# A change to a kernel

A Trainium2 kernel in Tile. Each change is traced through the code before it is run; then its result is given, and at the end why.

## The inputs

From the reference program:

~~~python
D_MODEL = 1024
BATCH = 1
SEQ = 512
DEPTH = 2
BLOCK = 128
EPS = 1e-6
ROPE_BASE = 10000.0
MLA_HEADS = 8
MLA_NOPE = 64
MLA_ROPE = 32
MLA_V = 64
MLA_Q_RANK = 384
MLA_KV_RANK = 256
SB_HEADS = 8
SB_DIM = 64
RET_HEADS = 8
RET_DK = 64
RET_DV = 64
BRANCH_WIDTH = 512
N_BRANCH = 3
D_FF = 4 * D_MODEL
IN_SIZES = (MLA_Q_RANK, MLA_KV_RANK, MLA_ROPE,
            SB_HEADS * SB_DIM, SB_HEADS * SB_DIM, SB_HEADS * SB_DIM,
            RET_HEADS * RET_DK, RET_HEADS * RET_DK, RET_HEADS * RET_DV, RET_HEADS * RET_DV,
            N_BRANCH * D_MODEL)
D_IN = sum(IN_SIZES)
kernel_name = "hybrid_mla_stickbreak_retention_gated"
_drawn_inputs = setup_inputs
def setup_inputs(seed: int = 0) -> dict:
    key = jax.random.key(seed)
    ks = jax.random.split(key, 16)
    f32 = jnp.float32
    def dense(k, shape, fan_in):
        return jax.random.normal(k, shape, f32) * fan_in ** -0.5
    def gain(k, shape):
        return 1.0 + 0.02 * jax.random.normal(k, shape, f32)
    x = jax.random.normal(ks[0], (BATCH, SEQ, D_MODEL), f32)
    offset = jax.random.randint(ks[1], (BATCH, 1), 0, 1024, dtype=jnp.int32)
    positions = offset + jnp.arange(SEQ, dtype=jnp.int32)[None, :]
    return {
        "x": x,
        "positions": positions,
        "norm_mix_g": gain(ks[2], (DEPTH, D_MODEL)),
        "w_in": dense(ks[3], (DEPTH, D_MODEL, D_IN), D_MODEL),
        "mla_q_norm_g": gain(ks[4], (DEPTH, MLA_Q_RANK)),
        "mla_w_uq": dense(ks[5], (DEPTH, MLA_Q_RANK, MLA_HEADS * (MLA_NOPE + MLA_ROPE)), MLA_Q_RANK),
        "mla_kv_norm_g": gain(ks[6], (DEPTH, MLA_KV_RANK)),
        "mla_w_ukv": dense(ks[7], (DEPTH, MLA_KV_RANK, MLA_HEADS * (MLA_NOPE + MLA_V)), MLA_KV_RANK),
        "ret_norm_g": gain(ks[8], (DEPTH, RET_HEADS * RET_DV)),
        "w_branch": dense(ks[9], (DEPTH, N_BRANCH, BRANCH_WIDTH, D_MODEL), BRANCH_WIDTH),
        "w_out": dense(ks[10], (DEPTH, D_MODEL, D_MODEL), D_MODEL),
        "norm_mlp_g": gain(ks[11], (DEPTH, D_MODEL)),
        "w_up": dense(ks[12], (DEPTH, D_MODEL, D_FF), D_MODEL),
        "w_down": dense(ks[13], (DEPTH, D_FF, D_MODEL), D_FF),
        "final_norm_g": gain(ks[14], (D_MODEL,)),
    }
def setup_inputs(seed=0):
    import zlib
    import numpy as np
    out = dict(_drawn_inputs(seed))
    spreads = {}
    factors = {'mla_q_norm_g': 8.0, 'mla_kv_norm_g': 8.0, 'ret_norm_g': 7.434, 'final_norm_g': 2.861}
    for name, (base, spread) in spreads.items():
        noise = np.random.default_rng([zlib.crc32(name.encode()), seed]).standard_normal(out[name].shape)
        drawn = base * np.exp(spread * noise) if base else spread * noise
        out[name] = __import__('jax').numpy.asarray(drawn.astype(out[name].dtype))
    for name, factor in factors.items():
        out[name] = (out[name] * factor).astype(out[name].dtype)
    return out
~~~

## The kernel

This version passes the check below. Parts that the changes do not touch are left out, as marked.

~~~python
from collections import deque
from contextlib import ExitStack
import numpy as np
import concourse.bass as bass
import concourse.tile as tile
from concourse import mybir
from concourse._compat import with_exitstack
F32 = mybir.dt.float32
R = mybir.dt.float32r
I32 = mybir.dt.int32
AF = mybir.ActivationFunctionType
ALU = mybir.AluOpType
AX = mybir.AxisListType
P = 128
D = 1024
S = 512
DEPTH = 2
EPS = 1e-6
NT = S // P
KD = D // P
DFF = 4096
HEADS = 8
PAIRS = HEADS // 2
# ... lines 24 to 31 left out
K_ZETA = K_XI + PAIRS * P
K_CD = K_ZETA + HEADS
K_FREQ = K_CD + PAIRS
K_END = K_FREQ + 32
G_MIX, G_MLP, G_CQ, G_CKV, G_RET, G_FIN, G_END = 0, 16, 32, 38, 42, 50, 58
# ... lines 37 to 81 stand in the diff
            hi = self.his[s][:, : nk * w].rearrange("p (k c) -> p k c", c=w)
            lo = self.los[s][:, : nk * w].rearrange("p (k c) -> p k c", c=w)
            self.last = (nc.scalar.copy(hi, src).ins, nc.vector.tensor_sub(lo, src, hi.bitcast(F32)).ins)
        elif form == "kv":
            hi = self.his[s][:, : nk * w].rearrange("p (k c) -> p k c", c=w)
            lo = self.los[s][:, : nk * w].rearrange("p (k c) -> p k c", c=w)
            for k in range(nk):
                a = src[:, k].rearrange("p (h s d) -> p h s d", s=2, d=64)
                b = hi[:, k].rearrange("p (s h d) -> p h s d", s=2, d=64)
                nc.scalar.copy(b, a)
                nc.vector.tensor_sub(lo[:, k].rearrange("p (s h d) -> p h s d", s=2, d=64), a, b.bitcast(F32))
        else:
            w = 128
            hi = self.his[s][:, : nk * w].rearrange("p (k c) -> p k c", c=w)
            lo = self.los[s][:, : nk * w].rearrange("p (k c) -> p k c", c=w)
            if form == 0:
                parts = [(0, 0, 96), (96, 80, 16), (112, 64, 16)]
            else:
                parts = [(64, 0, 64), (0, 64, 32), (32, 80, 16), (48, 64, 16)]
            for dst, at, n in parts:
                nc.scalar.copy(hi[:, :, dst : dst + n], src[:, :, at : at + n])
            for dst, at, n in parts:
# ... lines 104 to 114 stand in the diff
    def take(self, n=1):
        while self.n_split < self.n_take + n:
            self.split()
        got = list(range(self.n_take, self.n_take + n))
        self.n_take += n
        self.pump()
        return got, [self.views[u] for u in got]
    def done(self, got):
        for u in got:
            del self.views[u]
            self.free.append(self.slot.pop(u))
@with_exitstack
def trunk_kernel(
# ... lines 128 to 138 left out
    w_down: bass.AP,
    consts: bass.AP,
    out: bass.AP,
):
    nc = tc.nc
    sb = ctx.enter_context(tc.tile_pool(name="sb", bufs=1))
    psum = ctx.enter_context(tc.tile_pool(name="psum", bufs=1, space=bass.MemoryType.PSUM))
# ... lines 146 to 152 stand in the diff
        i = slots.popleft()
        t = sb.tile([P, 512], dtype, name=f"slot{i}", tag=f"slot{i}")
        owner[id(t)] = (i, t)
        return t
    def get2():
        return get(R), get(R)
    def put(*ts):
        for t in ts:
# ... lines 161 to 168 stand in the diff
    W = Weights(nc, raws, his, los, ahead=2)
    zt = deque(psum.tile([P, 2, 512], F32, name=f"z{i}", tag=f"z{i}") for i in range(2))
    tt = deque(psum.tile([P, 512], F32, name=f"t{i}", tag=f"t{i}") for i in range(2))
    dt = deque(psum.tile([P, 512], F32, name=f"d{i}", tag=f"d{i}")[:, :] for i in range(2))
    spare = [z[:, e] for z in zt for e in range(2)]
    def rot(q):
        t = q.popleft()
        q.append(t)
        return t
    phase = {"set": None, "first": None, "all": []}
    order = mybir.DependencyInfo(mybir.DependencyClass.NoSync, mybir.DependencyReason.DATA)
    def use_set(name):
# ... lines 181 to 183 left out
        for i in phase["all"]:
            tc.add_manual_dep(pre, i.name, order, reason="table set")
        phase.update(set=name, first=pre, all=[])
    def table(out, in_, func, **kw):
        i = nc.scalar.activation(out, in_, func, **kw).ins
        tc.add_manual_dep(i, phase["first"].name, order, reason="table set")
# ... lines 190 to 196 stand in the diff
        later.append((clock["t"] + delay, fn))
    def run_later():
        while later and later[0][0] <= clock["t"]:
            later.popleft()[1]()
    def flush():
# ... lines 202 to 224 stand in the diff
            a = live[0]
            if a[3] is not None:
                if isinstance(a[3], str):
                    if a[3] not in ready:
                        return
# ... lines 230 to 233 left out
            except StopIteration:
                live.popleft()
                if live:
                    live[0][1] = max(live[0][1], clock["t"])
    def finish():
        flush()
        while live:
# ... lines 241 to 244 left out
    def drive(dense):
        for y in dense:
# ... lines 247 to 254 left out
            W.pump()
            advance()
    def planes(ap, k):
        return ap.rearrange("(k p) c -> p k c", p=P)
    def plan_T(ap, width=256):
        v = planes(ap, 0)
        nk, cols = v.shape[1], v.shape[2]
        for c in range(0, cols, width):
            w = min(width, cols - c)
            step = 1024 // nk
            W.chunk([(v[:, :, c : c + w], 0)], nk, w, [(0, nk, a, a + min(step, w - a), None) for a in range(0, w, step)])
    def plan_N(ap, width=256):
        v = planes(ap, 0)
        nk, cols = v.shape[1], v.shape[2]
        for c in range(0, cols, width):
            W.chunk([(v[:, :, c : c + width], 0)], nk, width, [(0, nk // 2, 0, width, None), (nk // 2, nk, 0, width, None)])
    def plan_wide(ap):
# ... lines 272 to 277 stand in the diff
            plan_T(wi[:, C_SBQ : C_SBQ + 256], 128 if l == 0 else 256)
            plan_T(wi[:, C_SBK : C_SBK + 256])
            plan_N(wi[:, C_SBV : C_SBV + 256])
            v = planes(wi[:, C_SBV + 256 : C_SBV + 512], 0)
            kp = planes(wi[:, C_KPE : C_KPE + 32], 0)
            W.chunk([(v[:, 0:6], 0), (kp[:, 0:6], 256)], 6, 288, [(0, 3, 0, 288, None), (3, 6, 0, 288, None)])
            W.chunk([(v[:, 6:8], 0), (kp[:, 6:8], 256)], 2, 288, [(0, 2, 0, 288, None)])
# ... lines 285 to 289 left out
            uq = planes(mla_w_uq[l], 0)
            ukv = planes(mla_w_ukv[l], 0)
            def plan_uq(h0):
                W.chunk([(uq[:, :, h0 * 96 : h0 * 96 + 384], 0)], 3, 384, [(0, 3, 96 * e, 96 * e + 96, e % 2) for e in range(4)])
            def plan_ukv(i):
                W.chunk([(ukv[:, :, i * 512 : i * 512 + 512], 0)], 2, 512, [(0, 2, 0, 512, "kv")])
# ... lines 296 to 299 left out
            def plan_gates(n):
                for m in range(0, KD, GATE_RUN[n]):
                    w = GATE_RUN[n] * P
                    plan_T(wi[:, C_GATE + n * D + m * P : C_GATE + n * D + m * P + w])
                    plan_T(w_branch[l, n][:, m * P : m * P + w])
            plan_gates(1)
            plan_wide(wi[:, C_RQ : C_RQ + 512])
            plan_wide(wi[:, C_RK : C_RK + 512])
            plan_gates(0)
            plan_gates(2)
# ... lines 310 to 316 stand in the diff
    causal = buf("causal", [P, P])
    decay = buf("decay", [P, 2, PAIRS * P])
    xi = buf("xi", [P, PAIRS, P])
    zeta = buf("zeta", [P, HEADS])
    cdec = buf("cdec", [P, PAIRS])
    freq = buf("freq", [P, 32])
    gain = buf("gain", [P, G_END])
    rhalf = buf("rhalf", [P, DEPTH * 4])
    ones = buf("ones", [P, 1])
    mhalf = buf("mhalf", [P, HEADS])
    cos = buf("cos", [P, NT, 32])
    sin = buf("sin", [P, NT, 32])
    base = buf("base", [P, NT, 64])
    rcos = buf("rcos", [P, NT, 32])
    rsin = buf("rsin", [P, NT, 32])
    rstd_b = buf("rstd_b", [P, S])
    rkv_b = buf("rkv_b", [P, S])
    small = deque(buf(f"small{i}", [P, HEADS]) for i in range(10))
# ... lines 335 to 341 left out
    def to_rstd(ms, n, width, power=-0.5):
        a = tiny()
        nc.vector.tensor_scalar(a[:, :width], ms, 1.0 / n, EPS, op0=ALU.mult, op1=ALU.add)
        r = tiny()
        nc.gpsimd.tensor_tensor(r[:, :width], a[:, :width], mhalf[:, :width], op=ALU.pow)
        return r
    def token_sums(parts, n=NT):
        ps = rot(tt)
        for t in range(n):
            for i, a in enumerate(parts):
                nc.tensor.matmul(
                    ps[:, t : t + 1], a[:, t * P : (t + 1) * P], ones, start=(i == 0), stop=(i == len(parts) - 1)
                )
        return ps[:, :n]
    def row_sums(ps, sq):
        nc.tensor.matmul(ps, ones.to_broadcast([P, P]), sq, start=True, stop=True)
    def spread_to(ps, r, n=NT):
# ... lines 359 to 362 left out
    def spread(r, dst):
        ps = rot(tt)
        spread_to(ps, r)
        nc.vector.tensor_copy(dst, ps)
    def split_to(hi, lo, src, g=None):
        if g is None:
            nc.scalar.copy(hi, src)
            nc.vector.tensor_sub(lo, src, hi.bitcast(F32))
        else:
            nc.scalar.activation(hi, src, AF.Copy, scale=g)
            nc.vector.scalar_tensor_tensor(lo, in0=src, scalar=g, in1=hi.bitcast(F32), op0=ALU.mult, op1=ALU.subtract)
# ... lines 374 to 393 left out
    X = [(xh[k], xl[k]) for k in range(KD)]
    class Later:
        def __init__(self, parts, n, cols=slice(0, S)):
# ... lines 397 to 403 left out
    def tile_T(xs, evac):
        got, [(hi, lo)] = W.take()
        ps = dense_psum()
        nk = len(xs)
        yield from mm_T(ps, [hi[:, k] for k in range(nk)], [lo[:, k] for k in range(nk)], xs)
        W.done(got)
        evacuate(ps, lambda: evac(ps))
    def tiles_N(n_units, evac):
        got, vs = W.take(n_units)
# ... lines 413 to 420 left out
    def tiles_wide(evac):
        units = []
        for half in range(2):
            ps = [None, None]
            for u in range(4):
                if half == 0:
                    units.append(W.take())
                got, [(hi, lo)] = units[u]
                for i in range(2):
                    t = 2 * half + i
                    tok = slice(t * P, (t + 1) * P)
                    if u == 0:
                        ps[i] = dense_psum()
                    for kk in range(2):
                        k = 2 * u + kk
                        h, o = X[k][0][:, tok], X[k][1][:, tok]
                        nc.tensor.matmul(ps[i], h, hi[:, kk], start=(k == 0), stop=False)
                        nc.tensor.matmul(ps[i], h, lo[:, kk], start=False, stop=False)
                        nc.tensor.matmul(ps[i], o, hi[:, kk], start=False, stop=(k == KD - 1))
                        yield 681
                    if u == 3:
# ... lines 442 to 460 stand in the diff
    def mask(z, i, m):
        d = z[:, :, i * P : (i + 1) * P]
        nc.vector.tensor_add(d, d, m.unsqueeze(1).to_broadcast([P, 2, P]))
    def transposed_A(i, a):
        for e in range(2):
            ps = rot(tt)
            for m in range(i + 1):
                j = m if e == 0 else i - m
                nc.tensor.transpose(ps[:, m * P : (m + 1) * P], a[:, e, j * P : (j + 1) * P], ident)
            put_A(i, e, ps)
    def weighted(p, v, put_y):
        ps = rot(tt)
        for j in range(NT):
            for e in range(2):
                h = 2 * p + e
                nc.tensor.matmul(
# ... lines 477 to 481 left out
                    skip_group_check=True,
                )
        put_y(ps)
    def pairs_pipeline(first, second, last, need):
        units = [(p, i) for p in range(PAIRS) for i in range(NT)]
        n = len(units) + 2
        held = {}
# ... lines 489 to 501 left out
    def stick_breaking(qT, kT, v, yb):
# ... lines 503 to 523 left out
        def last(p):
# ... lines 525 to 529 left out
        def need(p):
            return f"sb{p}"
        yield from pairs_pipeline(first, transposed_A, last, need)
    def latent(qT, kT, v, ya):
        def first(p, i):
# ... lines 535 to 542 left out
            nc.vector.tensor_reduce(m[:, 0:2], z[:, :, :N], axis=AX.X, op=ALU.max, negate=True)
# ... lines 544 to 547 left out
            nc.vector.reciprocal(r[:, 0:2], s[:, 0:2])
# ... lines 549 to 551 left out
        def last(p):
            for h in (2 * p, 2 * p + 1):
                put(qT.pop(h), kT.pop(h))
            ya[p] = get2()
            weighted(p, v, lambda ps: split_to(*ya[p], ps))
            if p == PAIRS - 1:
                put(*v)
        def need(p):
# ... lines 560 to 566 stand in the diff
        def tput(*ts):
            for t in ts:
                if id(t) in owner:
                    put(t)
                else:
                    temps.append(t)
        def transposes(t):
            c = st[t]
            c["q"], c["k"], c["x"] = tget(), tget(), tget()
            ps = rot(tt)
            for p in range(PAIRS):
                nc.tensor.transpose(ps[:, p * P : (p + 1) * P], rq[t][:, p * P : (p + 1) * P], ident)
            nc.scalar.copy(c["q"], ps)
            if t:
                nc.vector.tensor_mul(c["x"], ps, xi.rearrange("p a c -> p (a c)"))
            ps = rot(tt)
            for p in range(PAIRS):
                nc.tensor.transpose(ps[:, p * P : (p + 1) * P], rk[t][:, p * P : (p + 1) * P], ident)
# ... lines 585 to 605 left out
        def outputs(t):
# ... lines 607 to 620 left out
            if t < NT - 1:
# ... lines 622 to 632 left out
                for e in range(2):
# ... lines 634 to 637 left out
                    add = ps[r, :256].rearrange("p (a d) -> p a d", a=PAIRS)
# ... lines 639 to 683 left out
        for t in range(NT):
# ... lines 685 to 687 left out
            if t:
                steps.append((store, t - 1))
            steps.append((outputs, t))
            steps.append((norms, t))
        steps.append((store, NT - 1))
        states = [get(), get()]
# ... lines 694 to 696 left out
        for i, (step, t) in enumerate(steps):
            yield (i + 1) / len(steps)
            step(t)
        put(*states)
    def setup():
        plan()
        xs = [get() for _ in range(KD)]
        nc.scalar.dma_start(gain, gains)
        for k in range(KD):
# ... lines 706 to 712 stand in the diff
        nc.gpsimd.dma_start(freq, consts[:, K_FREQ : K_FREQ + 32])
        nc.gpsimd.dma_start(strict, consts[:, K_STRICT : K_STRICT + P])
        nc.gpsimd.dma_start(causal, consts[:, K_CAUSAL : K_CAUSAL + P])
        nc.gpsimd.dma_start(decay.rearrange("p e c -> p (e c)"), consts[:, K_DEC : K_DEC + 1024])
        nc.gpsimd.dma_start(xi.rearrange("p a c -> p (a c)"), consts[:, K_XI : K_XI + 512])
# ... lines 718 to 721 left out
        for k in range(KD):
            split_to(xh[k], xl[k], xs[k], gain[:, G_MIX + k : G_MIX + k + 1])
        nc.scalar.activation(rhalf, gain[:, G_RET : G_RET + 8], AF.Copy, scale=0.5)
        box = {}
        def stat_first():
            for k in range(KD):
                i = nc.scalar.activation(xs[k], xs[k], AF.Square).ins
                tc.add_manual_dep(i, W.last[0].name, order, reason="after the first products' operands")
# ... lines 730 to 733 left out
        def tables():
# ... lines 735 to 737 left out
            tc.add_manual_dep(i, W.last[1].name, order, reason="after the first products' operands")
# ... lines 739 to 748 left out
            parts = []
# ... lines 750 to 754 left out
            src = ang
            for c in parts:
                nc.vector.scalar_tensor_tensor(r, in0=n, scalar=-c, in1=src, op0=ALU.mult, op1=ALU.add)
                src = r
# ... lines 759 to 770 left out
    def layer(l, box):
        held = {}
        def token_scale():
            r = box.pop("next")
            keep = held["rstd"] = buf(f"rstd_{l}", [P, NT])
# ... lines 776 to 786 left out
        def put_q(p):
            def go(ps):
                f, a, b, la, lb = get(), get(R), get(R), get(R), get(R)
                nc.vector.scalar_tensor_tensor(f, in0=ps, scalar=0.125, in1=rstd_b, op0=ALU.mult, op1=ALU.mult)
                for t, lo, r, o in ((a, la, slice(0, 64), slice(64, 128)), (b, lb, slice(64, 128), slice(0, 64))):
                    nc.scalar.copy(t[r], f[r])
                    nc.vector.tensor_sub(lo[r], f[r], t[r].bitcast(F32))
                    nc.vector.tensor_sub(lo[o], f[r], t[r].bitcast(F32))
                    nc.scalar.copy(t[o], f[r])
                put(f)
                sq[p] = (a, b, la, lb)
            return go
        def put_k(p):
            def go(ps):
                f, a, b = get(), get(R), get(R)
                nc.vector.tensor_mul(f, ps, rstd_b)
                for t, r, o in ((a, slice(0, 64), slice(64, 128)), (b, slice(64, 128), slice(0, 64))):
                    nc.scalar.copy(t[r], f[r])
                    nc.vector.tensor_sub(t[o], f[r], t[r].bitcast(F32))
                put(f)
                sk[p] = (a, b)
                ready.add(f"sb{p}")
            return go
# ... lines 810 to 815 stand in the diff
            yield from tile_T(X, put_k(p))
        yield from tiles_N(2, lambda ps, t: scaled_copy(sv[t][:, 0:256], ps[:, 0:256], t))
        def put_v2(ps, t):
            scaled_copy(sv[t][:, 256:512], ps[:, 0:256], t)
            scaled_copy(kpe[:, t], ps[:, 256:288], t)
        yield from tiles_N(3, put_v2)
        krot = get()
        def rotate_kpe():
            x1, x2 = kpe[:, :, 0:16], kpe[:, :, 16:32]
            c, s = cos[:, :, ::2], sin[:, :, ::2]
            tmp = get()
# ... lines 827 to 842 left out
            def go():
                ps = rot(tt)
                for t in range(NT):
                    nc.tensor.transpose(ps[:, t * P : (t + 1) * P], tmp[:, t * P : (t + 1) * P], ident)
                nc.scalar.copy(krot, ps)
                put(tmp)
# ... lines 849 to 858 left out
        def put_c(i):
            q = i < 3
            def go(ps):
                raw = get()
                hi, lo = get2()
                g = G_CQ + l * 3 + i if q else G_CKV + l * 2 + i - 3
                split_to(hi, lo, ps, gain[:, g : g + 1])
                nc.scalar.activation(raw, ps, AF.Square)
                cs[i] = (hi, lo)
                key = "q" if q else "kv"
                if key not in ssum:
                    ssum[key] = raw
                else:
                    nc.vector.tensor_add(ssum[key], ssum[key], raw)
                    put(raw)
                if i in (2, 4):
                    defer(lambda: stat_c(key, 384 if q else 256), 1500)
            return go
        tabs = {}
        def stat_c(key, n):
# ... lines 879 to 888 left out
            keep = held["r" + key] = buf(f"r{key}_{l}", [P, NT])
# ... lines 890 to 909 left out
        for dst in (rv, rg):
# ... lines 911 to 914 left out
        def put_mq(h):
            def go(ps):
                mq[h] = get()
                nc.vector.tensor_mul(mq[h], ps, tabs[h % 2])
                if h % 2:
                    ready.add(f"mla{h // 2}")
            return go
        def ukv(i):
            got, [(hi, lo)] = W.take()
            def put_mk(p):
                def go(ps):
                    for h, r in ((2 * p, slice(0, 64)), (2 * p + 1, slice(64, 128))):
                        o = slice(64, 128) if h % 2 == 0 else slice(0, 64)
                        mk[h] = get()
                        nc.vector.tensor_mul(mk[h][r], ps[r], rkv_b[r])
                        nc.scalar.copy(mk[h][o], krot[o])
# ... lines 931 to 970 left out
        def gates(n, ys, first, last):
            zs = []
            for m in range(0, KD, GATE_RUN[n]):
# ... lines 974 to 978 left out
                def put_branch(mm):
                    def go(ps):
                        z = zs.pop(0)
                        nc.vector.scalar_tensor_tensor(z, in0=z, scalar=1.0, in1=ps, op0=ALU.add, op1=ALU.mult)
                        if first:
                            merged[mm] = z
                        else:
                            nc.vector.tensor_add(merged[mm], merged[mm], z)
                            put(z)
                        if last:
                            hi, lo = get2()
                            nc.scalar.activation(hi, merged[mm], AF.Copy, scale=0.5)
                            nc.vector.scalar_tensor_tensor(
                                lo, in0=merged[mm], scalar=0.5, in1=hi.bitcast(F32), op0=ALU.mult, op1=ALU.subtract
                            )
                            put(merged[mm])
                            merged[mm] = (hi, lo)
# ... lines 996 to 1020 left out
        def put_rot(dst):
            def go(ps, t):
                A, B = get(), get()
                v = "p (h s f) -> p h s f"
                src, o, Av, Bv = (a.rearrange(v, h=HEADS, s=2) for a in (ps, dst[t], A, B))
                cv = rcos[:, t].unsqueeze(1).unsqueeze(1).to_broadcast([P, HEADS, 2, 32])
                sn = rsin[:, t].unsqueeze(1).unsqueeze(1).to_broadcast([P, HEADS, 2, 32])
                nc.vector.tensor_mul(Av, src, cv)
                nc.vector.tensor_mul(Bv, src, sn)
                nc.vector.tensor_sub(o[:, :, 0], Av[:, :, 0], Bv[:, :, 1])
                nc.vector.tensor_add(o[:, :, 1], Av[:, :, 1], Bv[:, :, 0])
                put(A, B)
            return go
        for dst in (rq, rk):
            yield from tiles_wide(put_rot(dst))
        defer(lambda: ready.add("ret"))
        yield ("finish",)
        yc = {p: get2() for p in range(PAIRS)}
        yield ("start", retention(l, rq, rk, rv, rg, yc), 44000)
        yield from gates(0, ya, False, False)
        yield ("finish",)
        ready.discard("ret")
        for p in range(PAIRS):
            ready.discard(f"sb{p}")
# ... lines 1045 to 1050 stand in the diff
                nc.gpsimd.dma_start(xm[k], x_dram[l][k])
        yield from gates(2, yc, False, True)
        defer(lambda: free_y(yc))
        defer(reload)
        stats = {}
        def new_x(m, g):
            q = get()
            nc.scalar.activation(q, xm[m], AF.Square)
            split_to(xh[m], xl[m], xm[m], gain[:, g + m : g + m + 1])
            if "s" not in stats:
                stats["s"] = q
            else:
                nc.vector.tensor_add(stats["s"], stats["s"], q)
                put(q)
        def put_out(m):
            def go(ps):
                nc.vector.tensor_add(xm[m], xm[m], ps)
                new_x(m, G_MLP + l * KD)
            return go
        M = Later(merged, KD)
        for m in range(KD):
            yield from tile_T(M, put_out(m))
        def free_M():
            for hi, lo in merged.values():
# ... lines 1075 to 1086 stand in the diff
            def go(ps):
                hi, lo = get2()
                h = get()
                nc.scalar.activation(h, ps, AF.Relu)
                nc.vector.tensor_mul(h, h, h)
                split_to(hi, lo, h)
                put(h)
                hid[m] = (hi, lo)
            return go
        def put_down(m, final):
            def go(ps):
                t = get()
                nc.vector.tensor_mul(t, ps, rstd2_b)
                nc.vector.tensor_add(xm[m], xm[m], t)
                put(t)
                if final:
                    new_x(m, G_MIX + (l + 1) * KD)
                    nc.gpsimd.dma_start(x_dram[l + 1][m], xm[m])
                    put(xm.pop(m))
            return go
        def put_last(m, c):
            def go(ps):
                q = get()
                v = xm[m][:, c]
                nc.vector.tensor_mul(q[:, :256], ps[:, :256], rstd2_b[:, c])
                nc.vector.tensor_add(v, v, q[:, :256])
                nc.scalar.activation(q[:, :256], v, AF.Square)
                nc.scalar.activation(v, v, AF.Copy, scale=gain[:, G_FIN + m : G_FIN + m + 1])
                if m == KD - 1:
                    stats["t"] = q
                elif "s" not in stats:
                    stats["s"] = q
                else:
                    nc.vector.tensor_add(stats["s"][:, :256], stats["s"][:, :256], q[:, :256])
                    put(q)
            return go
        def output(c):
            s, t = stats.pop("s"), stats.pop("t")
            r = to_rstd(token_sums([s, t], 2), D, 2)
            ps = rot(tt)
            spread_to(ps, r, 2)
            for m in range(KD):
# ... lines 1129 to 1135 stand in the diff
                for hf in range(2):
                    c = slice(hf * 256, hf * 256 + 256)
                    for m in range(KD):
                        yield from tile_T(Later(hid, KD, c), put_last(m, c))
                    defer(lambda c=c: output(c))
                return
            for m in range(KD):
                yield from tile_T(Later(hid, KD), put_down(m, g == 3))
            def free_h(hs):
                for hi, lo in hs:
                    put(hi, lo)
            hs = [hid.pop(k) for k in range(KD)]
            defer(lambda hs=hs: free_h(hs))
        def stat_next():
            box["next"] = to_rstd(token_sums([stats["s"]]), D, NT)
            put(stats.pop("s"))
        defer(stat_next, 3500)
# ... lines 1153 to 1182 left out
_OUTS = [((1024, 512), "float32")]
# ... lines 1184 to 1191 left out
def kernel(**inputs):
# ... lines 1193 to 1199 left out
    for name, a in _layout({n: inputs[n] for n in _INS}).items():
        arrays[f"in_{name}_dram"] = a
        args.append(nc.dram_tensor(f"in_{name}_dram", a.shape, _mybir.dt.from_np(a.dtype), kind="ExternalInput").ap())
    for i, (shape, dtype) in enumerate(_OUTS):
        dt = _mybir.dt.from_np(_np.dtype(dtype))
        args.append(nc.dram_tensor(f"out_{i}_dram", shape, dt, kind="ExternalOutput").ap())
# ... lines 1206 to 1208 left out
    got = tuple(r.results[0][f"out_{i}_dram"] for i in range(len(_OUTS)))
    return _np.ascontiguousarray(got[0].T)[None]
~~~

## The check

Each version is built for the chip and then run in the instruction-level simulator with its race detector on. The run must end, and the outputs must be finite and agree with the reference within bounds. A version can fail by a data race, a semaphore race, a deadlock, NaN or inf, wrong values, a read of memory that it has not written, or a refusal by the build. The simulator fills memory that was never written with NaN and refuses most reads of bytes that still belong to an earlier tile. Tile gives a tile its slot at its first write; tiles of one tag take their slots in the order in which the code first writes them, while other ready work may be reordered; a deadlock over slots is found when the kernel is built.

## Change 1, to the kernel above

~~~diff
--- before.py
+++ after.py
@@ -37,45 +37,99 @@
 class Weights:
     def __init__(self, nc, raws, his, los, ahead):
         self.nc = nc
-        self.raws = raws
         self.his = his
         self.los = los
         self.ahead = ahead
         self.chunks = []
         self.units = []
-        self.n_dma = 0
+        self.queues = {"c": deque(), "p": deque()}
+        self.pools = {"c": deque(raws), "p": deque()}
+        self.retired = []
+        self.bufs = {}
         self.n_split = 0
         self.n_take = 0
         self.free = deque(range(len(his)))
         self.slot = {}
         self.left = []
+        self.views = {}
     def chunk(self, srcs, k, cols, units):
         c = len(self.chunks)
         self.chunks.append((srcs, k, cols))
         self.left.append(len(units))
+        self.queues["c"].append(c)
         for u in units:
             self.units.append((c, u))
+    def block(self, kind, srcs):
+        c = len(self.chunks)
+        self.chunks.append((srcs, 4, 512))
+        self.left.append(None)
+        self.queues[kind].append(c)
+        return c
+    def product(self, fn, last):
+        self.units.append((None, (fn, last)))
     def raw(self, c):
         _, k, cols = self.chunks[c]
-        return self.raws[c % len(self.raws)][:, : k * cols].rearrange("p (k c) -> p k c", c=cols)
+        return self.bufs[c][1][:, : k * cols].rearrange("p (k c) -> p k c", c=cols)
+    def part(self, c, u):
+        b = self.bufs[c][1]
+        return b[u] if isinstance(b, tuple) else b[:, u * 1024 : (u + 1) * 1024]
+    def load(self, kind):
+        c = self.queues[kind].popleft()
+        self.bufs[c] = (kind, self.pools[kind].popleft())
+        if self.left[c] is not None:
+            view = self.raw(c)
+            for src, col in self.chunks[c][0]:
+                self.nc.sync.dma_start(view[:, :, col : col + src.shape[2]], src)
+            return
+        srcs = self.chunks[c][0]
+        if len(srcs) == 1:
+            b = self.bufs[c][1]
+            if isinstance(b, tuple):
+                for u in range(2):
+                    self.nc.sync.dma_start(self.wide(b[u]), srcs[0][:, 2 * u : 2 * u + 2])
+            else:
+                self.nc.sync.dma_start(b[:, :2048].rearrange("p (k c) -> p k c", c=512), srcs[0])
+            return
+        for n, src in enumerate(srcs):
+            for u in range(2):
+                self.nc.gpsimd.dma_start(
+                    self.wide(self.part(c, u)),
+                    src[:, 2 * u : 2 * u + 2],
+                    **({"accum_op": ALU.add} if n else {}),
+                )
+    @staticmethod
+    def wide(a):
+        return a.rearrange("p (k c) -> p k c", c=512)
     def dma(self):
-        c = self.n_dma
-        if c >= len(self.chunks):
+        self.load("c")
+    def feed(self):
+        for kind in ("c", "p"):
+            while self.queues[kind] and self.pools[kind]:
+                self.load(kind)
+    def release(self, c):
+        kind, b = self.bufs.pop(c)
+        if any(b is r for r in self.retired):
             return
-        self.n_dma += 1
-        view = self.raw(c)
-        for src, col in self.chunks[c][0]:
-            self.nc.sync.dma_start(view[:, :, col : col + src.shape[2]], src)
-    def start(self):
-        for _ in range(len(self.raws)):
-            self.dma()
+        self.pools[kind].append(b)
+        self.feed()
     def split(self):
         nc = self.nc
         u = self.n_split
-        c, (k0, k1, c0, c1, form) = self.units[u]
+        c, what = self.units[u]
         s = self.free.popleft()
         self.slot[u] = s
         self.n_split += 1
+        if c is None:
+            fn, last = what
+            src = fn()
+            hi, lo = self.his[s][:, :1024], self.los[s][:, :1024]
+            nc.scalar.copy(hi, src)
+            nc.vector.tensor_sub(lo, src, hi.bitcast(F32))
+            self.views[u] = (self.wide(hi), self.wide(lo))
+            if last is not None:
+                self.release(last)
+            return
+        k0, k1, c0, c1, form = what
         src = self.raw(c)[:, k0:k1, c0:c1]
         nk, w = k1 - k0, c1 - c0
         if form is None:
@@ -104,11 +158,10 @@
                 nc.vector.tensor_sub(
                     lo[:, :, dst : dst + n], src[:, :, at : at + n], hi[:, :, dst : dst + n].bitcast(F32)
                 )
-        self.views = getattr(self, "views", {})
         self.views[u] = (hi, lo)
         self.left[c] -= 1
         if self.left[c] == 0:
-            self.dma()
+            self.release(c)
     def pump(self):
         while self.free and self.n_split < min(len(self.units), self.n_take + self.ahead):
             self.split()
@@ -146,7 +199,7 @@
     dram = ctx.enter_context(tc.tile_pool(name="dram", bufs=1, space=bass.MemoryType.DRAM))
     def buf(name, shape, dt=F32):
         return sb.tile(shape, dt, name=name, tag=name)
-    N_SLOTS = 44
+    N_SLOTS = 42
     slots = deque(range(N_SLOTS))
     owner = {}
     def get(dtype=F32):
@@ -161,8 +214,20 @@
             slots.append(owner.pop(id(t))[0])
     xh = [buf(f"xh{k}", [P, S], R) for k in range(KD)]
     xl = [buf(f"xl{k}", [P, S], R) for k in range(KD)]
-    work = deque(buf(f"work{i}", [P, 2, 512]) for i in range(3))
-    aT = buf("aT", [P, 5, 512])
+    extra = buf("extra", [P, 1024])
+    work = deque()
+    hold = {}
+    def attention_buffers():
+        work.extend(buf(f"work{i}", [P, 2, 512]) for i in range(3))
+        hold["aT"] = buf("aT", [P, 5, 512])
+    def mlp_buffers():
+        work.clear()
+        a = hold["wide"] = buf("aT", [P, 2048])
+        w = [buf(f"work{i}", [P, 1024]) for i in range(3)] + [extra]
+        W.pools["c"].append(a)
+        pairs = [(w[0], w[1]), (w[2], w[3])]
+        W.pools["p"].extend(pairs)
+        W.feed()
     raws = [buf(f"raw{i}", [P, 2048]) for i in range(2)]
     his = [buf(f"whi{i}", [P, 1024], R) for i in range(4)]
     los = [buf(f"wlo{i}", [P, 1024], R) for i in range(4)]
@@ -190,7 +255,7 @@
         phase["all"].append(i)
     clock = {"t": 0}
     later = deque()
-    waiting = {}
+    lent = []
     ready = set()
     live = deque()
     def defer(fn, delay=0):
@@ -202,23 +267,24 @@
         while later:
             later.popleft()[1]()
     def dense_psum():
-        t = rot(dt)
-        while waiting.get(id(t)):
+        while not dt:
             later.popleft()[1]()
-        waiting[id(t)] = True
-        return t
+        return dt.popleft()
     def lend():
-        dt.extend(spare)
+        if not lent:
+            lent.append(True)
+            dt.extend(spare)
     def reclaim():
-        while any(waiting.get(id(t)) for t in spare):
+        lent.clear()
+        while not all(any(t is q for q in dt) for t in spare):
             later.popleft()[1]()
-        for t in spare:
-            if t in dt:
-                dt.remove(t)
+        own = [t for t in dt if not any(t is q for q in spare)]
+        dt.clear()
+        dt.extend(own)
     def evacuate(ps, fn):
         def go():
             fn()
-            waiting[id(ps)] = False
+            dt.append(ps)
         defer(go)
     def advance():
         while live:
@@ -272,6 +338,30 @@
         v = planes(ap, 0)
         for k in range(0, KD, 4):
             W.chunk([(v[:, k : k + 4], 0)], 4, 512, [(0, 2, 0, 512, None), (2, 4, 0, 512, None)])
+    def plan_strassen(ap):
+        v = planes(ap, 0)
+        w11, w12, w21, w22 = (v[:, 4 * i : 4 * i + 4, 512 * j : 512 * j + 512] for i in range(2) for j in range(2))
+        b11 = W.block("c", [w11])
+        s3 = W.block("p", [w12, w22])
+        s1 = W.block("p", [w11, w12])
+        b22 = W.block("c", [w22])
+        b21 = W.block("c", [w21])
+        def add(dst, a, b, u):
+            d = W.part(dst, u)
+            nc.vector.tensor_add(d, W.part(a, u), W.part(b, u))
+            return d
+        def plain(c, last=True):
+            for u in range(2):
+                W.product(lambda u=u: W.part(c, u), c if u and last else None)
+        plain(b11)
+        plain(s3, False)
+        for u in range(2):
+            W.product(lambda u=u: add(s3, s1, b22, u), None)
+        for u in range(2):
+            W.product(lambda u=u: add(s3, s3, b21, u), s3 if u else None)
+        plain(s1)
+        plain(b21)
+        plain(b22)
     def plan():
         for l in range(DEPTH):
             wi = w_in[l]
@@ -310,7 +400,10 @@
             plan_T(w_out[l])
             for g in range(4):
                 plan_T(w_up[l][:, g * D : g * D + D])
-                for _ in range(2 if (l, g) == (DEPTH - 1, 3) else 1):
+                if g < 3:
+                    plan_strassen(w_down[l][g * D : g * D + D, :])
+                    continue
+                for _ in range(2 if l == DEPTH - 1 else 1):
                     plan_T(w_down[l][g * D : g * D + D, :])
     ident = buf("ident", [P, P])
     strict = buf("strict", [P, P])
@@ -442,19 +535,20 @@
                         evacuate(ps[i], lambda t=t, q=ps[i]: evac(q, t))
                 if half == 1:
                     W.done(got)
-    flatA = aT.rearrange("p r c -> p (r c)")
     def put_A(i, e, ps):
+        aT = hold["aT"]
         if e == 0:
             dst = aT[:, 0 : i + 1, i * P : (i + 1) * P]
         else:
             a = (3 - i) * 512
-            dst = flatA[:, a : a + (i + 1) * 640].rearrange("p (m x) -> p m x", x=640)[:, :, 512:640]
+            dst = aT.rearrange("p r c -> p (r c)")[:, a : a + (i + 1) * 640].rearrange("p (m x) -> p m x", x=640)[:, :, 512:640]
         src = ps[:, : (i + 1) * P].rearrange("p (m x) -> p m x", x=P)
         if e == 0:
             nc.scalar.copy(dst, src)
         else:
             nc.vector.tensor_copy(dst, src)
     def get_A(e, j):
+        aT = hold["aT"]
         if e == 0:
             return aT[:, j, j * P :]
         return aT[:, 4 - j, : 512 - j * P]
@@ -560,7 +654,7 @@
             return f"mla{p}"
         yield from pairs_pipeline(first, transposed_A, last, need)
     def retention(l, rq, rk, rv, rg, yc):
-        temps = deque(aT[:, r] for r in range(5))
+        temps = deque(hold["aT"][:, r] for r in range(5))
         st = [{} for _ in range(NT)]
         def tget():
             return temps.popleft() if temps else get()
@@ -706,7 +800,7 @@
             nc.sync.dma_start(xs[k], x_dram[0][k])
             if k == 0:
                 W.dma()
-        W.dma()
+        W.feed()
         posi = buf("posi", [P, NT], I32)
         nc.gpsimd.dma_start(posi, positions)
         nc.gpsimd.dma_start(ident, consts[:, K_ID : K_ID + P])
@@ -810,6 +904,7 @@
         def scaled_copy(dst, ps, t):
             nc.scalar.activation(dst, ps, AF.Copy, scale=held["rstd"][:, t : t + 1])
         lend()
+        attention_buffers()
         for p in (0, 1):
             yield from tile_T(X, put_q(p))
         for p in (0, 1):
@@ -1045,6 +1140,8 @@
             ready.discard(f"mla{p}")
         free_y(ya)
         xm = {}
+        lend()
+        mlp_buffers()
         def reload():
             for k in range(KD):
                 xm[k] = get()
@@ -1075,12 +1172,15 @@
                 put(hi, lo)
         defer(free_M)
         rstd2_b = rkv_b
+        scale = {}
         def stat_mlp():
-            ps = rot(tt)
-            row_sums(ps, stats["s"])
+            r = to_rstd(token_sums([stats["s"]]), D, NT)
             put(stats.pop("s"))
-            nc.vector.tensor_scalar(rstd2_b, ps, 1.0 / D, EPS, op0=ALU.mult, op1=ALU.add)
-            nc.vector.reciprocal(rstd2_b, rstd2_b)
+            keep = scale["+"] = buf(f"rmlp_{l}", [P, NT])
+            nc.vector.tensor_copy(keep, r[:, :NT])
+            minus = scale["-"] = buf(f"nmlp_{l}", [P, NT])
+            nc.vector.tensor_scalar_mul(minus, keep, -1.0)
+            spread(keep, rstd2_b)
         defer(stat_mlp, 3500)
         hid = {}
         def put_up(m):
@@ -1129,7 +1229,147 @@
                 nc.vector.tensor_mul(xm[m][:, c], xm[m][:, c], ps[:, :256])
                 nc.sync.dma_start(out[m * P : (m + 1) * P, c], xm[m][:, c])
             put(s, t)
+        acc = {}
+        def strassen():
+            H, parts = {}, {}
+            def put_h(m):
+                i, q, b = m // 4, m % 4 // 2, m % 2
+                def go(ps):
+                    if b == 0:
+                        for t in range(2):
+                            H[t, i, q] = get()
+                    h = get()
+                    nc.scalar.activation(h, ps, AF.Relu)
+                    for t in range(2):
+                        c = slice(t * 256, t * 256 + 256)
+                        nc.scalar.activation(H[t, i, q][:, b * 256 : b * 256 + 256], h[:, c], AF.Square)
+                    put(h)
+                return go
+            def split_part(name, src, free=True):
+                got = parts[name] = []
+                for q in range(2):
+                    hi, lo = get2()
+                    split_to(hi, lo, src[q])
+                    got.append((hi, lo))
+                if free:
+                    put(*src)
+            def block(t, i):
+                return [H[t, i, q] for q in range(2)]
+            def ready_early():
+                split_part("P1", block(0, 0), False)
+                s = [get() for _ in range(2)]
+                for q in range(2):
+                    nc.vector.tensor_sub(s[q], H[0, 0, q], H[1, 0, q])
+                split_part("P7", s)
+            def ready_sums():
+                for q in range(2):
+                    nc.vector.tensor_sub(H[1, 0, q], H[1, 1, q], H[1, 0, q])
+                    nc.vector.scalar_tensor_tensor(
+                        H[0, 0, q], in0=H[1, 0, q], scalar=-1.0, in1=H[0, 0, q], op0=ALU.mult, op1=ALU.subtract
+                    )
+                split_part("P6", block(0, 0), False)
+            def ready_s4():
+                for q in range(2):
+                    nc.vector.scalar_tensor_tensor(
+                        H[0, 0, q], in0=H[0, 1, q], scalar=-1.0, in1=H[0, 0, q], op0=ALU.mult, op1=ALU.subtract
+                    )
+                put(*block(0, 1))
+                split_part("P3", block(0, 0))
+            banks = {}
+            def take_banks(name):
+                banks[name] = [dense_psum() for _ in range(2)]
+            def product(name, bank, begin, end):
+                if begin:
+                    take_banks(bank)
+                for u in range(2):
+                    got, [(hi, lo)] = W.take()
+                    for t in range(2):
+                        c = slice(t * P, (t + 1) * P)
+                        for kk in range(2):
+                            h, o = (a.rearrange("p (k c) -> p k c", c=256)[:, kk, c] for a in parts[name][u])
+                            ps = banks[bank][t]
+                            a = u == 0 and kk == 0
+                            z = u == 1 and kk == 1
+                            nc.tensor.matmul(ps, h, hi[:, kk], start=begin and a, stop=False, skip_group_check=True)
+                            nc.tensor.matmul(ps, h, lo[:, kk], start=False, stop=False, skip_group_check=True)
+                            nc.tensor.matmul(
+                                ps, o, hi[:, kk], start=False, stop=end and z, skip_group_check=True
+                            )
+                            yield 681
+                    W.done(got)
+                for hi, lo in parts.pop(name):
+                    put(hi, lo)
+            def add_to(bank, i, j, sign):
+                def go():
+                    for t in range(2):
+                        ps = banks[bank][t]
+                        r = scale[sign][:, 2 * i + t : 2 * i + t + 1]
+                        key = (2 * i + t, j)
+                        if key not in acc:
+                            acc[key] = get()
+                            nc.scalar.activation(acc[key], ps, AF.Copy, scale=r)
+                        else:
+                            nc.vector.scalar_tensor_tensor(
+                                acc[key], in0=ps, scalar=r, in1=acc[key], op0=ALU.mult, op1=ALU.add
+                            )
+                return go
+            def give(bank):
+                def go():
+                    dt.extend(banks.pop(bank))
+                return go
+            for m in range(KD):
+                yield from tile_T(X, put_h(m))
+                if m == 3:
+                    defer(ready_early)
+            defer(ready_sums)
+            need("P1", parts)
+            yield from product("P1", "B", True, False)
+            defer(add_to("B", 0, 0, "+"))
+            yield from product("P7", "D", True, False)
+            defer(add_to("D", 1, 1, "-"))
+            defer(lambda: split_part("P4", block(1, 1)))
+            need("P6", parts)
+            yield from product("P6", "B", False, False)
+            defer(add_to("B", 1, 0, "+"))
+            defer(lambda: split_part("P5", block(1, 0)))
+            need("P4", parts)
+            yield from product("P4", "D", False, True)
+            defer(add_to("D", 1, 0, "+"))
+            defer(give("D"))
+            defer(lambda: split_part("P2", block(0, 1), False))
+            need("P5", parts)
+            yield from product("P5", "B", False, False)
+            defer(add_to("B", 1, 1, "-"))
+            defer(ready_s4)
+            need("P2", parts)
+            yield from product("P2", "A", True, True)
+            defer(add_to("A", 0, 0, "+"))
+            defer(give("A"))
+            need("P3", parts)
+            yield from product("P3", "B", False, True)
+            defer(add_to("B", 0, 1, "-"))
+            defer(give("B"))
+        def need(name, parts):
+            while name not in parts:
+                later.popleft()[1]()
+        def fold(m):
+            def go():
+                ps = rot(tt)
+                for t in range(NT):
+                    a = acc[t, m // 4][:, m % 4 * P : (m % 4 + 1) * P]
+                    nc.tensor.transpose(ps[:, t * P : (t + 1) * P], a, ident)
+                nc.vector.tensor_add(xm[m], xm[m], ps)
+                if m % 4 == 3:
+                    put(*(acc.pop((t, m // 4)) for t in range(NT)))
+            return go
         for g in range(4):
+            if g < 3:
+                yield from strassen()
+                continue
+            for m in range(KD):
+                defer(fold(m), 3000 + 4000 * m)
+            if l < DEPTH - 1:
+                W.retired.append(hold["wide"])
             for m in range(KD):
                 yield from tile_T(X, put_up(m))
             if (l, g) == (DEPTH - 1, 3):
~~~

### Trace

**Step 1. The diff, hunk by hunk.**
- `Weights`: one ring of raw buffers becomes two queues and pools ("c", "p") plus `retired`, `bufs`, `block`, `product`, `load`, `feed`, `release`.
- `split`: gains a product branch, and the last unit of a chunk calls `release`.
- Slots: 44 become 42, and `extra` [P,1024] is added.
- `work`/`aT`: made by `attention_buffers()` per layer, and made again under the same tags by `mlp_buffers()` as weight buffers.
- PSUM: `waiting` is replaced by a free list `dt`; `lend` and `reclaim` are rewritten.
- `plan_strassen`: five blocks and fourteen units per w_down group, for g < 3.
- `put_A`, `get_A`, `retention`: read `hold["aT"]`.
- `setup`: `W.feed()`.
- Layer: `lend(); mlp_buffers()` before the last branch gates.
- `stat_mlp`: a row factor through `to_rstd`, with its negative, spread into `rstd2_b`.
- MLP: `strassen()` for g = 0..2, `fold`, and `W.retired.append(hold["wide"])` in layer 0.

**Step 2. Is the seven-product algebra right?**
With A = hidden (token half, feature half) and W = w_down blocks, the left operands are P1 = A11, P7 = A11−A21, P6 = −(A11+A22−A21), P4 = A22, P5 = A22−A21, P2 = A12, P3 = A11+A22−A21−A12. The right operands, in unit order, are w11; w12+w22; w11+w12+w22; that plus w21; w11+w12; w21; w22.

Bank B goes P1, +P6, +P5, +P3, and D goes P7, +P4.
- C00 = P1+P2 is A11w11+A12w21.
- C10 = (P1+P6)+(P7+P4): w11 gets A21, w12 and w22 cancel, w21 gets A22.
- C11 = −P7−(P1+P6+P5): w12 gets A21, w22 gets A22.
- C01 = −(P1+P6+P5+P3): w12 gets A11, w22 gets A12.

The signs "+", "-" in `add_to` agree. The algebra holds.

**Step 3. PSUM accumulation.**
`start=begin and a` is true once per bank, at u = 0, kk = 0; every output is a whole [P,512] bank, and no other group shares it. VectorE or ScalarE reads between products are synchronised partial reads, which the Trainium skill's PSUM page allows. `add_to("B", 0, 0, "+")` is queued before P7's 24 yields, and `need("P6", parts)` runs queued work before P6; `later` is a FIFO, and P6's split comes from `ready_sums`, queued earlier. If `add_to` were still queued at P6 it would read a later sum; when it runs depends on `drive`, whose middle lines are left out. 24 yields of 681 make it due at once.

**Step 4. Hidden indexing.**
m = 5: i = 1, q = 0, b = 1; columns 256..511 of H[t,1,0] hold feature plane 5. In `product`, u = q and kk = b, and `W.part(c, u)` covers planes 2u, 2u+1. `acc` key 2*i+t is the token tile. `fold(m)` transposes four tiles back to feature-major. Consistent.

**Step 5. Accumulating DMA.**
`load("p")` issues a plain load, then one with `accum_op`, both from gpsimd, where the skill requires accumulation. Both write the same bytes, so the second must wait on the first; Tile tracks the write-after-write. No cast: the sources are copied into F32 buffers.

**Step 6. Which row factor does `stat_mlp` give?**
Before: `rstd2_b` = 1/(ms+eps). Now `to_rstd` computes a `pow` by `mhalf`; its `power` argument is never used in the body. `tensor_copy(keep, r[:, :NT])` follows, with no squaring.

The hidden is relu(ps)², and ps has no row factor (`split_to(xh[m], xl[m], xm[m], gain…)` applies only the gain). The correct factor is therefore the square, 1/(ms+eps). If `mhalf` holds −0.5, as its name, the default power and its use as rstd elsewhere say, the MLP is scaled by (ms+eps)^−0.5. With ms well above 1 in layer 1, that is a large error. A finding of wrong values, if the build succeeds.

**Step 7. Lifetime of the "p" buffers across the layers.**
`plan()` is called once in `setup` and loops `for l in range(DEPTH)`, so `queues["p"]` holds s3, s1 for three groups of each layer: 12 entries, of which 6 belong to layer 1.

Layer 0, `mlp_buffers()`: `pairs = [(w[0], w[1]), (w[2], w[3])]` over tiles work0, work1, work2, `extra`; `feed()` loads g0's s3 into pair 0 and s1 into pair 1. At g0's P4 the last unit runs `self.release(last)`: pair 0 goes back and `feed` loads g1's s3. At P5 pair 1 takes g1's s1. g1 likewise brings in g2's. At g2's P4 pair 0 returns. Is it stopped here?

The only guard is `if any(b is r for r in self.retired)`, and `retired` receives only `hold["wide"]`, after g2, in the g = 3 branch. So `while self.queues[kind] and self.pools[kind]` sees six entries and one pair, and loads layer 1's g0 s3 into work0 and work1 of layer 0. At P5 layer 1's s1 goes into work2 and `extra`.

**Step 8. What then happens in layer 1?**
`attention_buffers()` makes fresh work0..2 of [P,2,512] under the same tags; `sb` has `bufs=1`. Their first write is in layer 1's attention. It can take the slot only when the old tile is released, and that release depends on all accessors of the old tile.

Those accessors include layer 1's g0 reads: `plain(s3, False)` for P7, both `add`s for s3, and `plain(s1)`. They are traced in layer 1's MLP, after the attention. Can they run ahead? Each product unit needs a `his`/`los` buffer out of four, reused in the order of units; the earlier units are consumed by matmuls of layer 1's gates, projections and up-products, and those depend on the attention outputs (`merged` through ya, yb). So the attention waits for the MLP's splits, and they wait for the attention. This is a slot cycle, certain on every schedule.

**Step 9. Does the "c" side do the same?**
`hold["wide"]` is retired at g = 3 of layer 0. `feed` never leaves it idle, so it holds one remaining chunk, and `release` then drops it. g = 3 still has w_up and w_down chunks to consume, so its last chunk belongs to layer 0. That side closes, and it shows the hazard was handled for one buffer only.

**Step 10. Remaining places.**
The space change is −4096 + 4096 plus four tiny [P,4] tiles; the total cannot be formed. The identity tests with `is` in `reclaim` work because `spare` holds the same objects that `dt` receives. `lend()` is guarded by `lent`.

**Step 11. Weighing.**
Two faults stand: the unsquared row factor, seen only in a finished run, and the slot cycle on work0..work2, which arises while the scheduler places tiles at build. The second is met first and no schedule avoids it. The forecast is a deadlock found at build.

Verdict before the run: it deadlocks (chance of passing: 3 in 100).

### Result

The version deadlocked.

~~~text
DeadlockException: Deadlock detected!
Tile work0_6333 (needed by I-6753, InstActivation from kernel.py::253) is waiting for a slot of tag 'work0' (without tag= or offset=, a tile's tag is its name) of pool 'sb' (bufs=1); all of that tag's slots are held by work0_3417.
Tile work1_6334 (needed by I-6793, InstActivation from kernel.py::253) is waiting for a slot of tag 'work1' (without tag= or offset=, a tile's tag is its name) of pool 'sb' (bufs=1); all of that tag's slots are held by work1_3418.
Tile slot21_7886 (needed by I-7888, InstTensorCopy from kernel.py::1025) is waiting for a slot of tag 'slot21' (without tag= or offset=, a tile's tag is its name) of pool 'sb' (bufs=1); all of that tag's slots are held by slot21_6329.
Tile slot5_7898 (needed by I-7900, InstTensorCopy from kernel.py::1025) is waiting for a slot of tag 'slot5' (without tag= or offset=, a tile's tag is its name) of pool 'sb' (bufs=1); all of that tag's slots are held by slot5_6330.
Tile slot16_7901 (needed by I-7903, InstTensorCopy from kernel.py::1025) is waiting for a slot of tag 'slot16' (without tag= or offset=, a tile's tag is its name) of pool 'sb' (bufs=1); all of that tag's slots are held by slot16_6331.
Tile slot1_7730 (needed by I-7732, InstTensorCopy from kernel.py::1025) is waiting for a slot of tag 'slot1' (without tag= or offset=, a tile's tag is its name) of pool 'sb' (bufs=1); all of that tag's slots are held by slot1_6808.
Tile slot33_7733 (needed by I-7735, InstTensorCopy from kernel.py::1025) is waiting for a slot of tag 'slot33' (without tag= or offset=, a tile's tag is its name) of pool 'sb' (bufs=1); all of that tag's slots are held by slot33_6924.
Tile slot27_6980 (needed by I-6983, InstTensorCopy from kernel.py::898) is waiting for a slot of tag 'slot27' (without tag= or offset=, a tile's tag is its name) of pool 'sb' (bufs=1); all of that tag's slots are held by slot27_6749.
[cut]
~~~

## Trying a fix

Steps 7 and 8 found it: `work0_3417` and `work1_3418` are layer 0's pair, `work0_6333` and `work1_6334` layer 1's attention tiles. The slot lines likely queue behind; the message is cut. Both pairs must retire before g = 2. Step 6's unsquared factor is mended too.

~~~diff
--- before.py
+++ after.py
@@ -226,5 +226,5 @@
         w = [buf(f"work{i}", [P, 1024]) for i in range(3)] + [extra]
         W.pools["c"].append(a)
-        pairs = [(w[0], w[1]), (w[2], w[3])]
+        pairs = hold["pairs"] = [(w[0], w[1]), (w[2], w[3])]
         W.pools["p"].extend(pairs)
         W.feed()
@@ -1178,5 +1178,5 @@
             put(stats.pop("s"))
             keep = scale["+"] = buf(f"rmlp_{l}", [P, NT])
-            nc.vector.tensor_copy(keep, r[:, :NT])
+            nc.vector.tensor_mul(keep, r[:, :NT], r[:, :NT])
             minus = scale["-"] = buf(f"nmlp_{l}", [P, NT])
             nc.vector.tensor_scalar_mul(minus, keep, -1.0)
@@ -1365,4 +1365,6 @@
         for g in range(4):
             if g < 3:
+                if g == 2 and l < DEPTH - 1:
+                    W.retired.extend(hold["pairs"])
                 yield from strassen()
                 continue
~~~

At g = 2 of layer 0 both pairs already hold that group's sums, so `release` drops them after their last split and layer 1's six entries wait for its own `mlp_buffers()`. No tile is added. The square restores 1/(ms+eps), if `mhalf` is −0.5. A second slot cycle, a race around the accumulating DMAs, or the rounding of the seven products could still show; these are moderate risks. Chance of passing: 66 in 100.

The patched version passed the check.

The run confirms that the slot cycle is gone; nothing was run on a chip. The patch cures the fault and gives up only the loading of layer 1's first sums before its `mlp_buffers()`. "Both pairs must retire before g = 2" is too strict: any point after group 1 has released them, so that group 2's sums are loaded, and before their last splits of group 2 is enough. The squaring took `mhalf` as −0.5 from a left-out line, and no run tested it alone. `to_rstd` still ignores `power`.

## Why change 1 failed

By the tag rule of the check and `bufs=1`, the next layer's tile gets its slot only after the last access to the old one, so nothing may be loaded into the old one whose reads can run only after the new tile's first write. Layer 1's sums are such data, since their splits wait for layer 1's attention, which writes the new tiles. Before the change this could not arise: `work` and `aT` were made once, before the layers, and the weights had `raws` of their own. The patched version loads layer 1's sums only into layer 1's `work` tiles and into `extra`, which is made once, before the layers.

On a chip. The build stops while the instructions are being ordered, so no program exists and nothing reaches a chip.

The trace in hindsight. The forecast was right. Steps 7 and 8 decided it, and the patched version, in which both pairs are retired, gets past the build and passes.

Step 3 is false: "24 yields of 681". `yield 681` follows three matmuls, in loops of 2×2×2, so a product has 8 yields and 24 matmuls. `add_to` is queued with delay 0, and whether it has run before P6 rests on left-out lines of `drive`.

Step 6's row factor was never run by itself: the build stopped before any values existed, and the patched version squares the factor in the same run that retires the pairs. Its pass agrees with `mhalf` holding −0.5, which is not printed. "With ms well above 1" is a guess.

To carry over. When a prefetch queue planned across layers feeds buffers whose tags are made again in the next layer, check at each buffer's last use in a layer that the release cannot load into the old tile data whose reads must wait for the new tile's first write.
